# A change to a kernel

A Trainium2 kernel in raw Bass. Each change is traced through the code before it is run; then its result is given, and at the end why.

## The inputs

From the reference program:

~~~python
D_MODEL = 1024
BATCH = 1
SEQ = 512
DEPTH = 2
GRID_W = 64
CTX_LEN = 256
N_MIXERS = 2
N_MLA_LAYERS = (DEPTH + 1) // 2
N_GDN_LAYERS = DEPTH // 2
DEEPNORM_ALPHA = (2.0 * DEPTH) ** 0.25
DEEPNORM_BETA = (8.0 * DEPTH) ** -0.25
N_MOD = 6
LN_EPS = 1e-5
RMS_EPS = 1e-6
MLA_HEADS = D_MODEL // 128
MLA_Q_RANK = D_MODEL // 2
MLA_KV_RANK = D_MODEL // 4
MLA_NOPE = 128
MLA_ROPE = 64
MLA_V = 128
MLA_IN_W = MLA_Q_RANK + MLA_KV_RANK + MLA_ROPE
MLA_SCALE = (MLA_NOPE + MLA_ROPE) ** -0.5
Q_BLOCK = 128
ROPE_THETA = 10000.0
GDN_K_HEADS = D_MODEL // 128
GDN_V_HEADS = 2 * GDN_K_HEADS
GDN_DK = 128
GDN_DV = 128
GDN_KW = GDN_K_HEADS * GDN_DK
GDN_VW = GDN_V_HEADS * GDN_DV
GDN_QKV_W = 2 * GDN_KW + GDN_VW
GDN_IN_W = GDN_QKV_W + GDN_VW + 4 * GDN_V_HEADS
GDN_CONV = 5
CHUNK = 64
D_FF = int(math.ceil(8 * D_MODEL / 3 / 256)) * 256
N_MIXERS_2 = 3
EXPAND = 2
E_WIDTH = EXPAND * D_MODEL
HEAD_DIM = 128
N_Q_HEADS = E_WIDTH // HEAD_DIM
N_KV_HEADS = max(1, N_Q_HEADS // 4)
def setup_inputs(seed=0):
    out = dict(first_inputs(seed))
    for name, value in second_inputs(seed + 1).items():
        if name != "x":
            out[name + "_2"] = value
    return out
def setup_inputs(seed=0):
    import zlib
    import numpy as np
    out = dict(_drawn_inputs(seed))
    spreads = {}
    factors = {'ctx': 3.332,
     'b_mod': 6.288,
     'ln1_b': 4.061,
     'ln2_b': 3.774,
     'mla_q_norm': 8.0,
     'mla_kv_norm': 8.0,
     'gdn_norm': 8.0,
     'ctx_2': 8.0,
     'c_ctx_2': 5.061,
     'ada_b_2': 8.0,
     'attn_w_in_2': 2.947,
     'attn_sink_2': 8.0,
     's5_w_in_2': 4.284,
     's5_lam_re_2': 64.0,
     's5_lam_im_2': 64.0,
     's5_log_step_2': 64.0,
     's5_b_re_2': 64.0,
     's5_b_im_2': 64.0,
     's5_c_re_2': 64.0,
     's5_c_im_2': 64.0,
     's5_d_2': 4.739,
     's5_glu_w_2': 8.0,
     's5_glu_b_2': 64.0}
    for name, (base, spread) in spreads.items():
        noise = np.random.default_rng([zlib.crc32(name.encode()), seed]).standard_normal(out[name].shape)
        drawn = base * np.exp(spread * noise) if base else spread * noise
        out[name] = jnp.asarray(drawn.astype(out[name].dtype))
    for name, factor in factors.items():
        out[name] = (out[name] * factor).astype(out[name].dtype)
    return out
~~~

## The kernel

This version passes the check below. Parts that the changes do not touch are left out, as marked.

~~~python
import numpy as np
import concourse.bass as bass
from concourse import mybir
F32 = mybir.dt.float32
ACT = mybir.ActivationFunctionType
ALU = mybir.AluOpType
AX = mybir.AxisListType
D = 1024
LAT, CTX = 512, 256
T = LAT + CTX
KD = D // 128
GRID_W = 64
# ... lines 13 to 20 left out
LATS = ((0, 512),)
# ... lines 22 to 34 left out
PRODUCTS = [
    ("q_up", 4, 2), ("k_up", 2, 2), ("v_up", 2, 2), ("mla_out", 8, 2),
    ("ffn_in0", 8, 2), ("ffn_out0", KF, 1),
    ("gdn_q", 8, 2), ("gdn_kv", 8, 2), ("gdn_ba", 8, 1), ("gdn_z", 8, 2), ("gdn_out", 16, 1), ("ffn_in1", 8, 2), ("ffn_out1", KF, 1),
    ("att_qk", 8, 2), ("att_v", 8, 2), ("att_z", 8, 2), ("att_out", 16, 1),
    ("s5_in", 8, 2), ("s5_glu", 16, 1), ("s5_z", 8, 2), ("s5_out", 16, 1),
]
class Core:
    def __init__(self, nc, ins):
        self.nc, self.ins = nc, ins
        self.sems, self.live, self.spent = 0, [], []
        f = lambda name, *shape: nc.alloc_sbuf_tensor(name, [128, *shape], F32)
        self.hu = f("hu", 2, KD, T)
        self.h, self.u = self.hu[:, 0], self.hu[:, 1]
        self.ring = f("ring", 2, SLOT)
        self.tmp = f("tmp", 2, 2, T)
        self.mod = f("mod", 144, 4)
        self.vec = f("vec", ins["vecs"].shape[1])
# ... lines 53 to 55 left out
        self.fold = f("fold", 2, KD, 2)
# ... lines 57 to 59 left out
        self.spill = nc.dram_tensor("spill", (128, KD * T), F32, kind="Internal").ap().rearrange("p (k t) -> p k t", k=KD)
        self.area_size = (nc.sbuf_bytes_remaining // 4) - 40
        self.area = f("area", self.area_size)
        self.P = nc.alloc_psum_tensor("P", [128, 4, 1024], F32)
        self.ring_ready = [self.sem(f"ring_ready{s}") for s in range(2)]
        self.mm_done = self.sem("mm_done")
        self.live = []
# ... lines 67 to 72 left out
    def sem(self, name):
        self.sems += 1
        got = self.nc.alloc_semaphore(f"{name}_{self.sems}")
        self.live.append(got)
        return got
    def clear_sems(self):
        assert not self.spent
        self.spent, self.live = self.live, []
    def block(self):
        if self.spent:
            self.nc.clear_and_free_semaphores(self.spent)
            self.spent = []
# ... lines 85 to 97 left out
    def prefetch(self, sp, name):
# ... lines 99 to 102 left out
        at = self.first[order[i]]
        for g in range(min(2, self.ins["w_" + order[i]].shape[0])):
            sp.wait_ge(self.mm_done, at + g - 1)
# ... lines 106 to 108 left out
def stream(c, sp, name, ahead=True, more=None, flat=False):
    at, groups = c.first[name], c.ins["w_" + name].shape[0]
    def body(g, s, first):
        if not first:
            sp.wait_ge(c.mm_done, g + (at - 1))
# ... lines 114 to 121 left out
    if ahead:
        c.prefetch(sp, name)
class GdnQueries:
# ... lines 125 to 130 stand in the diff
        for g in range(2, self.groups):
            sp.wait_ge(c.mm_done, self.at + g - 1)
# ... lines 133 to 136 left out
    def tensor(self, pe):
        c, at, (a, b) = self.c, self.at, LATS[0]
        for g in range(self.groups):
# ... lines 140 to 142 left out
            if g >= 2:
                pe.wait_ge(self.act_done, g - 1)
            if g == 0:
# ... lines 146 to 157 stand in the diff
        self.head.scalar(eng)
        for g in range(self.groups):
            eng.wait_ge(c.mm_done, g + (self.at + 1))
# ... lines 161 to 167 stand in the diff
                self.late(g - 1)
    def scalar_last(self, eng):
        eng.wait_ge(self.vec_done, self.groups)
        self.late(self.groups - 1)
# ... lines 172 to 178 stand in the diff
        for g in range(self.groups - 1):
            self.conv(dve, g)
    def vector_last(self, dve):
        self.conv(dve, self.groups - 1)
def dense(c, name, x, segs, act, vec=None, act_frees=True, pool=None, vector=None, mods=None, late=None, pe_first=None, settle=None, head=None, start=None):
    nc = c.nc
    kt, per = c.shape_of(name)
    at, groups = c.first[name], c.ins["w_" + name].shape[0]
    act_done, vec_done = c.sem(name + "_act_done"), c.sem(name + "_vec_done")
    freed = act_done if act_frees else vec_done
    c.vec_done = vec_done
    with c.block() as block:
        @block.sync
        def _(sp):
            if start:
                start(sp)
            def more(sp, g):
# ... lines 196 to 278 left out
    for part, to in enumerate((cos, sin)):
        sp.dma_start(to, c.ins[tabs[0]][:, LAT * part:LAT * part + LAT]).then_inc(landed, 16)
def dense_tokens(c, name, x, width, out, turn, rope=None):
    nc = c.nc
    kt, _ = c.shape_of(name)
    at, groups = c.first[name], c.ins["w_" + name].shape[0]
    copied, partner, turned, kept, done, laid = (
        c.sem(f"{name}_{n}") for n in ("copied", "partner", "turned", "kept", "turn_done", "laid"))
# ... lines 287 to 290 left out
    with c.block() as block:
# ... lines 292 to 346 left out
        def _(dve):
            dve.wait_ge(landed, 48)
            for n in range(blocks):
# ... lines 350 to 352 left out
                nc.vector.tensor_tensor(c.tmp[:, n % 2, 0, 0:LAT], spare[n % 2], sin, ALU.mult).then_inc(turned, 1)
                dve.wait_ge(turned, n + 1)
                dve.wait_ge(kept, n + 1)
                nc.vector.tensor_tensor(y[:, n, 0:LAT], y[:, n, 0:LAT], c.tmp[:, n % 2, 0, 0:LAT], ALU.add).then_inc(done, 1)
def split(x, n):
    return x.rearrange("p (b m) -> p b m", b=2)[:, :, 0:n]
def split_flat(x):
# ... lines 360 to 367 stand in the diff
    at, groups = c.first[name], c.ins["w_" + name].shape[0]
    plain = 1 if head else 0
    sem = lambda what: c.sem(f"{name}_{what}")
    act_done, vec_done = sem("act_done"), sem("vec_done")
    freed = act_done if act_frees else vec_done
    c.vec_done = vec_done
# ... lines 374 to 376 left out
    mixed, whole = sem("mixed"), sem("whole")
    t1, t2, t3, t4 = sums
    e1, e5, e7 = parts
    b11, b12, b21, b22 = (x[:, q * i:q * i + q, n * j:n * j + n] for i in range(2) for j in range(2))
    wide = lambda slot, i: c.ring[:, slot, 128 * q * i:128 * q * (i + 1)].rearrange("p (a b) -> p a b", a=2)
# ... lines 382 to 392 stand in the diff
            if ahead:
                ahead.sync(sp)
            if start:
                start(sp)
            def more(sp, g):
# ... lines 398 to 475 left out
        def _(eng):
# ... lines 477 to 483 left out
            def finish(g, s, first):
                if plain and first and s == 0:
                    eng.wait_ge(c.mm_done, at + 1)
                else:
                    eng.wait_ge(whole, g + (1 - plain))
                if vec and not first:
                    eng.wait_ge(vec_done, g - 1)
                if norm and g >= 2:
                    eng.wait_ge(norm.gathered, 2 * g - 3)
                last = None
                for j in range(2):
                    last = act(g, j, tile(s, j), c.tmp[:, s, j, :]) or last
                last.then_inc(act_done, 1)
                if late and not (first and s == 0):
                    eng.wait_ge(vec_done, g)
                    late(g - 1)
            def body(g, s, first):
# ... lines 501 to 510 left out
                eng.wait_ge(seven_p, g + (1 - plain))
# ... lines 512 to 528 left out
                norm.scalar_last(eng, 0)
            for g in range(groups):
# ... lines 531 to 537 stand in the diff
            if late:
                eng.wait_ge(vec_done, groups)
                late(groups - 1)
        @block.vector
        def _(dve):
# ... lines 543 to 548 left out
            def sums_of(g, s, first):
                slot = (at + s) % 2
                a11, a12, a21, a22 = (wide(slot, i) for i in range(4))
                fresh = first and s == plain
                dve.wait_ge(c.ring_ready[slot], landed(g, s))
                if not fresh:
                    dve.wait_ge(s_used, g - plain)
# ... lines 556 to 579 left out
            def finish(g, s, first):
                if not (plain and first and s == 0):
                    dve.wait_ge(c.mm_done, g + (at + 1))
                    tt(bank(s, 1, 0), bank(s, 1, 0), e1, ALU.add).then_inc(whole, 1)
                if vec:
                    dve.wait_ge(act_done, g + 1)
                    last = None
                    for j in range(2):
                        last = vec(g, j, tile(s, j), c.tmp[:, s, j, :]) or last
                    last.then_inc(vec_done, 1)
# ... lines 590 to 612 left out
            def last_group(g, s):
# ... lines 614 to 625 left out
                dve.wait_ge(c.mm_done, at + g + 1)
                norm.add(dve, k + 1, 0, bank(s, 1, 0))
                dve.wait_ge(vec_done, g)
# ... lines 629 to 644 left out
            if norm:
                if mods:
# ... lines 647 to 658 stand in the diff
    cols = 128 * q
    at, w = c.first[name], c.ins["w_" + name]
    groups = w.shape[0] // 2
    zero, odd = at % 2, (at + 1) % 2
    sem = lambda what: c.sem(f"{name}_{what}")
    act_done, vec_done = sem("act_done"), sem("vec_done")
    c.vec_done = vec_done
# ... lines 666 to 668 left out
    a11_in, a21_in, mixed, whole = (sem(f) for f in ("a11_in", "a21_in", "mixed", "whole"))
    t1, t2, t3, t4 = sums
    e1, e5, e7 = parts
    s1, s2, s4 = three
# ... lines 673 to 679 stand in the diff
        def _(sp):
            if start:
                start(sp)
            for g in range(groups):
                if g:
# ... lines 685 to 691 left out
                    sp.wait_ge(c.mm_done, at + 2 * g - 1)
# ... lines 693 to 708 left out
        def _(pe):
# ... lines 710 to 717 left out
            for g in range(groups):
                if g:
                    pe.wait_ge(a11_in, 16 * g)
                else:
# ... lines 722 to 727 stand in the diff
                    pe.wait_ge(t1_made, len(t1))
# ... lines 729 to 743 left out
                product(bank(g, 0, 0), a12, rows(b21), False).then_inc(c.mm_done, 1)
# ... lines 745 to 748 left out
                pe.sem_inc(c.mm_done, 1)
            if norm:
                pe.wait_ge(act_done, groups - 1)
                norm.sums(pe, (0, (2, 2)), (1, (3, 3)))
        @block.scalar
        def _(eng):
            copy = lambda o, i: nc.scalar.activation(o, i, ACT.Copy)
            def finish(g):
                eng.wait_ge(whole, g + 1)
                if vec and g >= 2:
                    eng.wait_ge(vec_done, g - 1)
# ... lines 760 to 769 stand in the diff
                if norm and g == 2:
                    if back:
                        eng.wait_ge(back, 16)
                    norm.prescale(eng, 2 * groups - 2)
                eng.wait_ge(one_p, g + 1)
                copy(e1, bank(g, 0, 0)).then_inc(one_k, 1)
# ... lines 776 to 799 left out
        def _(dve):
            tt = nc.vector.tensor_tensor
            def spread(runs, a, b, made, wait=None):
                k = 0
                for r in runs:
                    m = r.shape[1]
                    pick = lambda y: y[:, k:k + m, :] if not isinstance(y, list) else y[0][:, k:k + m, :]
                    tt(r, pick(a), pick(b), ALU.subtract).then_inc(made, 1)
                    k += m
# ... lines 809 to 815 stand in the diff
                    dve.wait_ge(a21_in, 16 * g)
                    dve.wait_ge(five_p, g)
# ... lines 818 to 826 stand in the diff
                    dve.wait_ge(c.ring_ready[zero], tile_in(0))
# ... lines 828 to 896 left out
            if mods:
                mods.finish(dve)
            if norm:
                last_group(groups - 1)
# ... lines 901 to 907 stand in the diff
        (self.squared, self.gathered, self.scaled, self.grown, self.squared_last, self.heaped, self.gathered_last, self.folded,
# ... lines 909 to 918 stand in the diff
    def part(self, hf):
# ... lines 920 to 923 left out
    def square(self, act, g):
        act.wait_ge(self.c.vec_done, g + 1)
        self.c.nc.scalar.activation(self.c.tmp[:, g % 2, :, 0:self.width], self.c.h[:, 2 * g:2 * g + 2, 0:self.width], ACT.Square
                                    ).then_inc(self.squared, 1)
    def gather(self, eng, tt, g):
        a, b = (self.c.tmp[:, g % 2, j, 0:self.width] for j in range(2))
        more = self.more[:, 0:self.width]
        eng.wait_ge(self.squared, g + 1)
        if g == 0:
            tt(more, a, b, ALU.add).then_inc(self.gathered, 1)
            return
        eng.wait_ge(self.gathered, 2 * g - 1)
        tt(more, more, a, ALU.add).then_inc(self.gathered, 1)
        eng.wait_ge(self.gathered, 2 * g)
        tt(more, more, b, ALU.add).then_inc(self.gathered, 1)
# ... lines 939 to 943 left out
        mods = lambda at: c.mod[:, at:at + KD, self.fold[0]:self.fold[0] + e]
        gain, shift = (c.vec[:, VEC_AT[x]:VEC_AT[x] + KD] for x in (self.gain, self.shift))
# ... lines 946 to 973 left out
        more = self.more[:, a:b]
# ... lines 975 to 1008 left out
        mean, square, root = (self.c.token[:, n, 0:self.tiles] for n in range(3))
# ... lines 1010 to 1023 left out
    def __init__(self, c, name, norm, gain, shift, parts, ctx=None, to=None):
        self.c, self.norm, self.width, self.gain, self.shift, self.parts, self.ctx = c, norm, norm.width, gain, shift, parts, ctx
        self.unit, self.arrive, self.got, self.settled = (c.sem(f"{name}_{n}") for n in ("unit", "arrive", "got_ctx", "settled"))
        self.to = c.h if to is None else to
# ... lines 1028 to 1035 left out
        h, V, norm = self.c.h, self.c.nc.vector, self.norm
# ... lines 1037 to 1058 left out
    def scalar(self, act):
        c = self.c
        if self.ctx is not None:
            act.wait_ge(self.got, 16)
        for k in range(KD):
            act.wait_ge(self.unit, k + 1)
            for e, (a, b) in enumerate(self.parts):
                last = c.nc.scalar.activation(c.u[:, k, a:b], c.h[:, k, a:b], ACT.Identity, scale=self.scale(e, k), bias=self.bias(e, k))
            if self.ctx is not None:
                scale, add = self.ctx
                last = c.nc.scalar.activation(c.u[:, k, LAT:T], c.h[:, k, LAT:T], ACT.Identity, scale=scale(k), bias=add(k))
            last.then_inc(self.arrive, 1)
def settle_norm(c, head, done=None):
# ... lines 1072 to 1094 left out
class Again:
    def __init__(self, c, name, scale, add):
        self.c, self.scale, self.add = c, scale, add
        self.arrive = c.sem(name + "_arrive")
    def scalar(self, act):
        c = self.c
        for k in range(KD):
            c.nc.scalar.activation(c.u[:, k, 0:LAT], c.h[:, k, 0:LAT], ACT.Identity, scale=self.scale(k), bias=self.add(k)
                                   ).then_inc(self.arrive, 1)
    def vector(self, dve):
        pass
def attention(c, name, rounds, per, window, q, k, v, out, at, scale, rope=None, sink=None, pool_work=None):
    nc = c.nc
    ahead, slots = 4, 5
# ... lines 1109 to 1129 left out
    width = lambda n: 128 * len(units[n][3])
# ... lines 1131 to 1136 left out
    with c.block() as block:
# ... lines 1138 to 1165 left out
                last.then_inc(sem["turned"], 1)
# ... lines 1167 to 1187 left out
                    act.wait_ge(sem["turned"], n - slots + 1)
# ... lines 1189 to 1191 left out
                act.wait_ge(sem["turned"], n + 1)
# ... lines 1193 to 1207 left out
        def _(dve):
# ... lines 1209 to 1231 left out
            def finish(n):
                dve.wait_ge(sem["prob"], n + 1)
                nc.vector.reciprocal(small[:, n % slots, 6:7], small[:, n % slots, 2:3]).then_inc(sem["inv"], 1)
# ... lines 1235 to 1247 left out
def gdn_scratch(c):
    dram = lambda name, *shape: c.nc.dram_tensor(name, shape, F32, kind="Internal").ap()
    c.gdn = {"nt": dram("gdn_nt", 16, 128, 1536), "at": dram("gdn_at", 8, 4, 128, 512), "kt": dram("gdn_kt", 8, 128, 768),
# ... lines 1251 to 1259 stand in the diff
        for t in range(6):
            for k in range(KD):
                last = c.nc.tensor.matmul(self.pba[:, t, :], c.u[:, k, 128 * t:128 * t + 128], c.ring[:, slot, 64 * k:64 * k + 64],
                                          start=k == 0, stop=k == KD - 1)
        last.then_inc(c.mm_done, 1)
    def keep(self, act):
        act.wait_ge(self.c.mm_done, self.first + 1)
        self.c.nc.scalar.activation(self.ba[:, :, :], self.pba, ACT.Copy)
def gdn_prepare(c, qkv, cols, at):
# ... lines 1269 to 1272 left out
    N = 6 * 32
    masks = qkv[:, 4:7, LAT:T]
    shift = qkv[:, 7, LAT:T]
# ... lines 1276 to 1281 left out
    rs = c.u[:, :, :].rearrange("p a b -> p (a b)")
    stat = c.stat[:, :, :].rearrange("p a b -> p (a b)")
    rsq = lambda i: rs[:, 1280 * (i % 4):1280 * (i % 4) + 1280]
    PF = c.P[:, :, :].rearrange("p a b -> p (a b)")
    sums = [PF[:, 1536 * n:1536 * n + T + LAT] for n in range(2)]
    pba, pg = PF[:, 3072:3072 + 384].rearrange("p (t n) -> p t n", t=6), PF[:, 3584:3584 + 4 * 96]
# ... lines 1288 to 1417 left out
def gdn_heads(c, qkv, cols, at, gain):
# ... lines 1419 to 1421 left out
    tmp = c.tmp[:, :, :, :].rearrange("p a b c -> p (a b c)")
    cut = lambda x, a, n: x[:, a:a + n]
# ... lines 1424 to 1441 left out
    NB = [cut(ring, 1024 * n, 1024)[0:96].rearrange("p (r c) -> p r c", r=32) for n in range(2)]
# ... lines 1443 to 1449 left out
    ms, rs = c.view(at + 3328, 8), c.view(at + 3336, 8)
# ... lines 1451 to 1454 left out
    PF = c.P[:, :, :].rearrange("p a b -> p (a b)")
    bank = lambda n, w=512, o=0: PF[:, 512 * n + o:512 * n + o + w]
# ... lines 1457 to 1476 left out
    chain, turned = sem("solve"), sem("solved")
    zeroed, h_back = sem("zeroed"), sem("h_back")
# ... lines 1479 to 1481 left out
    msq, mean, root, inv, unit, turn_o, kept_o, made = (
        sem(n) for n in ("msq", "mean", "root", "inv", "unit", "turn_o", "kept_o", "made"))
# ... lines 1484 to 2050 left out
    used = [0] * len(spaces)
# ... lines 2052 to 2124 left out
def s5_mixer(c):
    nc = c.nc
    NB, H, CH, CX = 16, 8, S5_CHUNKS, S5_CTX
    CL = CH - CX
    at = c.first["s5_in"]
# ... lines 2130 to 2133 left out
    rest = 2 * S5_HALF
# ... lines 2135 to 2145 left out
    NF = 14
    turn = [x for b in range(NB - NF) for x in (("y", b), ("k", NF + b))] + [("y", b) for b in range(NB - NF, NB)]
# ... lines 2148 to 2159 left out
    bank = lambda n: c.P[:, n // 2, 512 * (n % 2):512 * (n % 2) + 512]
# ... lines 2161 to 2163 left out
    parted, cleared, apart_used = S("parted"), S("cleared"), S("apart_used")
    spilled, const, skipped, in_kept, b_done, b_kept, chain, reloaded = (
        S(n) for n in ("spilled", "const", "skipped", "in_kept", "b_done", "b_kept", "chain", "reloaded"))
# ... lines 2167 to 2522 left out
CONDS = 34 * T
MOD_SLOT = 28160
# ... lines 2525 to 2551 left out
    before = [sum(len(mod_conds(m)) for m in range(lo, n)) for n in range(lo, hi + 1)]
# ... lines 2553 to 2558 left out
    def vector(eng):
        for n in range(lo, hi):
            i = n - lo
            eng.wait_ge(landed[i % len(slots)], 16 * (i // len(slots) + 1))
            for k, cc in enumerate(mod_conds(n)):
                if i or k:
                    eng.wait_ge(made, before[i] + k)
                mod_product(c, n, cc, slots[i % len(slots)], junk).then_inc(made, 1)
        mod_finish(c, eng, lo, hi, made, before[-1])
    return pool, vector
class ModStream:
    def __init__(self, c, name, lo, groups, fresh=None, hold=None, each=2):
        self.c, self.lo, self.groups, self.fresh, self.hold, self.each = c, lo, groups, fresh, hold, each
        self.landed = [c.sem(f"{name}_mod_landed{s}") for s in range(2)]
        self.made, self.ready = c.sem(name + "_mod_made"), c.sem(name + "_mod_ready")
        self.slots = [c.view(MOD_SLOT, D), c.stat[:, :, :].rearrange("p a b -> p (a b)")[:, 0:D]]
        self.count = 0
# ... lines 2576 to 2601 left out
    def finish(self, dve):
        mod_finish(self.c, dve, self.lo, self.lo + self.each * self.groups, self.made, self.count)
# ... lines 2604 to 2608 left out
VEC_AT = {}
# ... lines 2610 to 2614 left out
def opening(c, lat, k_rope):
# ... lines 2616 to 2620 left out
    conds = c.view(CONDS, 2, D)
    first_w = [c.view(D * n, D) for n in range(16)]
    junk = flat(c.stat[:, :, :])[:, 0:D]
    tmp = c.tmp[:, :, :, :].rearrange("p a b c -> p (a b c)")
    weights = [c.ring[:, n % 2, 1024 * (n // 2):1024 * (n // 2) + 1024] for n in range(4)] + [tmp[:, 1024 * n:1024 * n + 1024] for n in range(3)]
    sq = [c.stat[:, 0, :], c.stat[:, 1, :], c.view(MOD_SLOT, T), c.view(24832, T)]
    rs = [c.view(19 * T, T), c.view(20 * T, T)]
    base, eps = c.view(25600, 16), c.eps[:, 0:1]
    N, K = 128, S5_POW
# ... lines 2630 to 2640 left out
    turned = take(16, N)
# ... lines 2642 to 2708 left out
            def tile(n, segs=BOTH):
                pe.wait_ge(w_in[n], 16)
                pe.wait_ge(kept, n - 3)
                for a, b in segs:
                    for k in range(KD):
                        last = mmul(c.P[:, n - 4, a:b], weights[n][:, 128 * k:128 * k + 128], u[:, k, a:b], start=k == 0, stop=k == KD - 1)
                if segs[-1][1] == T:
                    last.then_inc(mm, 1)
# ... lines 2717 to 2888 left out
def program(nc, ins, out):
    c = Core(nc, ins)
    P = c.P
    act_fn, vec_fn = nc.scalar.activation, nc.vector
    h, u, area = c.h, c.u, c.view
    vcol = lambda name: (lambda k: c.vec[:, VEC_AT[name] + k:VEC_AT[name] + k + 1])
# ... lines 2895 to 2901 stand in the diff
        def act(g, j, ps, tmp):
            if sums and len(conds) == 1:
                return act_fn(split_tile(tmp[:, 0:LAT].unsqueeze(1)), split(ps, LAT // 2), ACT.Copy,
                              scale=c.mod[:, bass.ds(g * per + (j + gate), 1), conds[0]:conds[0] + 1].rearrange("p a b -> p (a b)"))
            if sums:
                for cc, (a, b), at_ in ((conds[0], (0, 384), 0), (conds[0], (384, LAT), 512), (conds[1], (LAT, T), 640)):
                    last = act_fn(tmp[:, a:b], ps[:, at_:at_ + b - a], ACT.Copy,
                                  scale=c.mod[:, bass.ds(g * per + (j + gate), 1), cc:cc + 1].rearrange("p a b -> p (a b)"))
                return last
            for cc, (a, b) in zip(conds, ((0, LAT), (LAT, T))):
                last = act_fn(tmp[:, a:b], ps[:, a:b], ACT.Copy, scale=c.mod[:, bass.ds(g * per + (j + gate), 1), cc:cc + 1].rearrange("p a b -> p (a b)"))
            return last
        def vec(g, j, ps, tmp):
            w = T if len(conds) > 1 else LAT
            hk, heap = h[:, one(g * per + j), 0:w], c.heap[:, 0:w].unsqueeze(1)
            if back and isinstance(g, int) and g + j == 0:
                vec_fn.wait_ge(h_back, 16)
            vec_fn.scalar_tensor_tensor(out=hk, in0=hk, scalar=ALPHA, in1=tmp[:, 0:w].unsqueeze(1), op0=ALU.mult, op1=ALU.add
                                        ).then_inc(mixed, 1)
            vec_fn.wait_ge(mixed, g * per + (j + 1))
            if isinstance(g, int) and g + j == 0:
                last = vec_fn.tensor_copy(heap, hk)
            else:
                if j:
                    vec_fn.wait_ge(heaped, g + 1)
                else:
                    vec_fn.wait_ge(c.vec_done, g)
                last = vec_fn.tensor_tensor(heap, heap, hk, ALU.add)
            if j < per - 1:
                last.then_inc(heaped, 1)
# ... lines 2932 to 2938 stand in the diff
        w = T if len(conds) > 1 else LAT
        def act(g, j, ps, tmp):
            return act_fn(tmp[:, 0:w], ps[:, 0:w], ACT.Silu if j == 0 else ACT.Copy)
        def vec(g, j, ps, tmp):
            if j == 0:
                return None
            other = c.tmp[:, g_slot[0], 0, 0:w]
            return vec_fn.tensor_tensor(hidden[:, one(g), 0:w], other.unsqueeze(1), tmp[:, 0:w].unsqueeze(1), ALU.mult)
# ... lines 2947 to 2958 left out
        def product_split(g, j, ps, tmp):
# ... lines 2960 to 2962 left out
            if spill and g == KF - KD:
                vec_fn.wait_ge(spill[1], 16)
            return vec_fn.tensor_tensor(split_tile(hidden[:, one(g), 0:w]), split_tile(pairs_first[0][:, 0:w].unsqueeze(1)),
# ... lines 2966 to 2974 stand in the diff
        return [area(at + n * i, n) for i in range(3)]
    def cut(x, at, q, n):
        return x[:, at:at + q * n].rearrange("p (k t) -> p k t", t=n)
    flat_u = u.rearrange("p k t -> p (k t)")
    def three_in_u(q):
        return [flat_u[:, T + 128 * q * n:T + 128 * q * (n + 1)] for n in range(3)]
    def parts_in_stat(n):
        return [flat_stat[:, n * i:n * i + n] for i in range(3)]
# ... lines 2983 to 2986 left out
        def vec(g, j, ps, tmp):
            d = dst[:, one(g * 2 + j), 0:2 * n]
            return vec_fn.tensor_tensor(d, d, tmp[:, 0:2 * n].unsqueeze(1), ALU.mult)
# ... lines 2990 to 2994 left out
        def vec(g, j, ps, tmp):
            d = dst[:, one(g * 2 + j), 0:w]
            return vec_fn.tensor_tensor(d, d, tmp[:, 0:w].unsqueeze(1), ALU.mult)
# ... lines 2998 to 3003 left out
    early = mod_stage(c, "q_up", 16, 36, mod_slots, flat_stat[:, 0:D])
    dense(c, "q_up", lat, BOTH, lambda g, j, ps, tmp: act_fn(q_all[:, one(g * 2 + (j + 1)), :], ps[:, 0:T].unsqueeze(1), ACT.Copy),
          pool=early[0], vector=early[1], settle=lambda sp: sp.wait_ge(c.s5_stored, 48))
    late = mod_stage(c, "k_up", 36, 42, mod_slots, flat_stat[:, 0:D])
# ... lines 3008 to 3022 left out
    norm = Norm(c, "ln1_0", T, 16, (0, 1), u[:, 7, :], "ln1_g0", "ln1_b0", 24, (0, 1))
# ... lines 3024 to 3027 left out
    def make_norm(*which, **more):
        def make():
            c.clear_sems()
            norms[:] = [Norm(c, *which, **more)]
            norms[0].ctx_in = c.sem("ctx_in")
            return norms[0]
        return make
    aside = hidden[:, KF - KD:KF, :]
    head = Head(c, "ln1_0", norm, vcol("ln1_g0"), vcol("ln1_b0"), BOTH, to=aside)
    spilled = c.sem("ffn_in0_spilled")
    flat_h = h.rearrange("p k t -> p (k t)")
    sums = [flat_h[:, 1536 * n:1536 * n + 1536].rearrange("p (k t) -> p k t", k=4) for n in range(3)]
    three = [flat_h[:, 4608 + 512 * n:5120 + 512 * n].rearrange("p (a b) -> p a b", a=2) for n in range(3)]
    def put_aside(sp):
        sp.wait_ge(head.settled, 1)
        sp.dma_start(c.spill, aside).then_inc(spilled, 16)
    feed_forward(0, (0, 1), BOTH, hidden,
                 (lambda pool: s5_tables(c, pool, [area(KF * T, 7840)], 3, 8), None),
                 mods=ModStream(c, "ffn_in0", 50, KF, each=1), head=head,
                 sums=([sums[0], sums[1], u[:, 0:4, T // 2:T], sums[2]], three),
# ... lines 3048 to 3054 stand in the diff
    at = 32 * T
    cols = area(at, 8, 6, 6, 2, 2) if False else None
    cols_flat = area(at, 1152)
# ... lines 3058 to 3061 left out
    def convolved(first, segs):
        w = segs[-1][1]
        tapped = c.sem(f"gdn_tapped{first}")
        def raw_rows(g, j, ps, tmp):
# ... lines 3066 to 3068 left out
        def short_conv(g, j, ps, tmp):
# ... lines 3070 to 3084 left out
        def silu(g):
# ... lines 3086 to 3088 left out
    raw_rows, short_conv, silu = convolved(0, LATS)
    spilled = c.sem("gdn_q_spilled")
    def put_aside(sp):
        sp.wait_ge(head.settled, 1)
        sp.dma_start(c.spill[:, :, 0:LAT], h[:, :, 0:LAT]).then_inc(spilled, 16)
    queries = GdnQueries(c, u, raw_rows, short_conv, silu, head, put_aside)
# ... lines 3095 to 3101 stand in the diff
    gdn_prepare(c, qkv, cols, at)
    gdn_heads(c, qkv, cols, at, c.vec[:, VEC_AT["gdn_norm"]:VEC_AT["gdn_norm"] + 1])
    c.clear_sems()
# ... lines 3105 to 3121 stand in the diff
    head.got = norm.ctx_in
    qk = area(0, 20, T)
    v2 = area(20 * T, 6, 512)
# ... lines 3125 to 3136 left out
    attention(c, "att", 4, 4, True,
# ... lines 3138 to 3140 left out
              out=lambda i, j, t: qk[:, i * 4 + j, 128 * t:128 * t + 128],
              at=24 * T, scale=ATT_SCALE,
# ... lines 3143 to 3152 stand in the diff
    p, y5 = area(0, 16, LAT), area(S5_HALF, 16, LAT)
    def glu_act(g, j, ps, tmp):
        at = VEC_AT["s5_glu_b"] + 2 * g + j
# ... lines 3156 to 3158 left out
    dense_big(c, "s5_glu", p, LAT // 2, glu_act, [[area(20480 + 2048 * n, 8, 256)] for n in range(4)], parts_in_stat(LAT // 2),
# ... lines 3160 to 3169 stand in the diff
    b = w.reshape(k // 128, 128, n // (per * width), per, width)
    return np.ascontiguousarray(b.transpose(2, 1, 3, 0, 4)).reshape(n // (per * width), 128, -1)
# ... lines 3172 to 3179 left out
    for name, width, half in (("mla", 64, 16), ("att", 128, 32)):
# ... lines 3181 to 3196 left out
    before, after, open_ = np.where(b >= a, 0, -1e30), np.where(b <= a, 0, -1e30), np.zeros((128, 128))
# ... lines 3198 to 3243 left out
    vec = {"sink": np.broadcast_to(x["attn_sink_2"][0], (128, 16)), "c": columns(x["c"][0]), "c_ctx": columns(x["c_ctx"]),
           "c_2": columns(x["c_2"][0]), "c_ctx_2": columns(x["c_ctx_2"]), "mla_q_norm": columns(x["mla_q_norm"][0]),
           "mla_kv_norm": columns(x["mla_kv_norm"][0]), "gdn_norm": columns(x["gdn_norm"][0]), "s5_d": columns(x["s5_d_2"][0]),
           "s5_glu_b": columns(x["s5_glu_b_2"][0])}
# ... lines 3248 to 3265 left out
~~~

## The check

Each version is built for the chip and then run in the instruction-level simulator with its race detector on. The run must end, and the outputs must be finite and agree with the reference within bounds. A version can fail by a data race, a semaphore race, a deadlock, NaN or inf, wrong values, a read of memory that it has not written, or a refusal by the build. The simulator fills memory that was never written with NaN and refuses most reads of bytes that still belong to an earlier tile. The race detector takes semaphore waits and drains, with what follows from them, as order. Queue order serves between TensorE's matmuls and transposes, except in the row-tile case below; on another engine it does not order a compute instruction's write after an earlier compute instruction's read, whatever the distance. It also counts as data races, when nothing orders them, two engines on one PSUM bank and 32-partition quadrant, reads included; two matmuls from different row tiles of one tiling mode into one bank and quadrant; and two Pool instructions in which different Q7 cores both read or both write the same 16 partitions, the cores being counted from each operand's start partition. A wait on an engine's compute instruction covers its earlier compute instructions. Most reads of SBUF or PSUM bytes last written under another tensor's name are refused, padding included.

## Change 1, to the kernel above

~~~diff
--- before.py
+++ after.py
@@ -125,6 +125,7 @@
     def __init__(self, c, x, act, vec, late, head, aside):
         self.c, self.x, self.act, self.vec, self.late, self.head, self.aside = c, x, act, vec, late, head, aside
         self.at, self.groups = c.first["gdn_q"], 4
+        self.turned = 1 - head.norm.turn
         self.act_done, self.vec_done = c.sem("gdn_q_act_done"), c.sem("gdn_q_vec_done")
     def sync(self, sp):
         c = self.c
@@ -146,12 +147,12 @@
                 for k in range(KD):
                     pe.wait_ge(self.head.arrive, k + 1)
                     for j in range(2):
-                        last = c.nc.tensor.matmul(c.P[:, 2 + j, a:b], w(j, k), self.x[:, k, a:b], start=k == 0, stop=k == KD - 1,
+                        last = c.nc.tensor.matmul(c.P[:, 2 * self.turned + j, a:b], w(j, k), self.x[:, k, a:b], start=k == 0, stop=k == KD - 1,
                                                   skip_group_check=True)
             else:
                 for j in range(2):
                     for k in range(KD):
-                        last = c.nc.tensor.matmul(c.P[:, 2 - 2 * (g % 2) + j, a:b], w(j, k), self.x[:, k, a:b], start=k == 0, stop=k == KD - 1)
+                        last = c.nc.tensor.matmul(c.P[:, 2 * ((g + self.turned) % 2) + j, a:b], w(j, k), self.x[:, k, a:b], start=k == 0, stop=k == KD - 1)
             last.then_inc(c.mm_done, 1)
     def scalar(self, eng):
         c = self.c
@@ -161,7 +162,7 @@
             if g >= 2:
                 eng.wait_ge(self.vec_done, g - 1)
             for j in range(2):
-                last = self.act(g, j, c.P[:, 2 - 2 * (g % 2) + j, :], c.tmp[:, g % 2, j, :])
+                last = self.act(g, j, c.P[:, 2 * ((g + self.turned) % 2) + j, :], c.tmp[:, g % 2, j, :])
             last.then_inc(self.act_done, 1)
             if g:
                 eng.wait_ge(self.vec_done, g)
@@ -172,7 +173,7 @@
     def conv(self, dve, g):
         dve.wait_ge(self.act_done, g + 1)
         for j in range(2):
-            last = self.vec(g, j, self.c.P[:, 2 - 2 * (g % 2) + j, :], self.c.tmp[:, g % 2, j, :])
+            last = self.vec(g, j, self.c.P[:, 2 * ((g + self.turned) % 2) + j, :], self.c.tmp[:, g % 2, j, :])
         last.then_inc(self.vec_done, 1)
     def vector(self, dve):
         self.head.vector(dve)
@@ -360,8 +361,29 @@
     return x.rearrange("p (b m) -> p b m", b=2)
 def split_tile(x):
     return x.rearrange("p o (b m) -> p (o b) m", b=2)
+class Rest:
+    def __init__(self, c, act, vec, tile, corner, e1, groups, plain, at, whole, act_done, vec_done, freed):
+        self.c, self.act, self.vec, self.tile, self.corner, self.e1 = c, act, vec, tile, corner, e1
+        self.groups, self.plain, self.at = groups, plain, at
+        self.whole, self.act_done, self.vec_done, self.freed = whole, act_done, vec_done, freed
+    def mix(self, dve):
+        dve.wait_ge(self.c.mm_done, self.at + self.groups)
+        self.c.nc.vector.tensor_tensor(self.corner, self.corner, self.e1, ALU.add).then_inc(self.whole, 1)
+    def scalar(self, eng):
+        g, s, last = self.groups - 1, (self.groups - 1) % 2, None
+        eng.wait_ge(self.whole, self.groups - self.plain)
+        for j in range(2):
+            last = self.act(g, j, self.tile(s, j), self.c.tmp[:, s, j, :]) or last
+        last.then_inc(self.act_done, 1)
+    def vector(self, dve):
+        g, s, last = self.groups - 1, (self.groups - 1) % 2, None
+        dve.wait_ge(self.act_done, self.groups)
+        for j in range(2):
+            last = self.vec(g, j, self.tile(s, j), self.c.tmp[:, s, j, :]) or last
+        last.then_inc(self.vec_done, 1)
+        dve.wait_ge(self.vec_done, self.groups)
 def dense_seven(c, name, x, n, act, sums, parts, vec=None, act_frees=True, pool=None, mods=None, late=None, head=None,
-                ready=None, start=None, settle=None, three=None, over=False, after=None, ahead=None, norm=None):
+                ready=None, start=None, settle=None, three=None, over=False, after=None, ahead=None, norm=None, defer=False):
     nc = c.nc
     kt, _ = c.shape_of(name)
     q = kt // 2
@@ -382,11 +404,14 @@
     s1, s2, s4 = three or (c.ring[:, 0, 2048:2560].rearrange("p (a b) -> p a b", a=2),
                            c.ring[:, 1, 2048:2560].rearrange("p (a b) -> p a b", a=2), c.ring[:, :, 2560:2816])
     col = lambda a, k: a[:, k // 2, 128 * (k % 2):128 * (k % 2) + 128]
-    turned = 1 if ahead or isinstance(head, Head) else 0
+    source = ahead.head if ahead else head if isinstance(head, Head) else None
+    turned = 1 - source.norm.turn if source else 0
     eight_p = sem("p8") if norm else None
     tile = lambda s, j: c.P[:, 2 * (s ^ turned) + j, :]
     bank = lambda s, j, h: tile(s, j)[:, 512 * h:512 * h + n]
     landed = lambda g, s: (g - s) * 8 + 16 * ((at + s) // 2 + 1)
+    if defer:
+        c.rest = Rest(c, act, vec, tile, bank((groups - 1) % 2, 1, 0), e1, groups, plain, at, whole, act_done, vec_done, freed)
     with c.block() as block:
         @block.sync
         def _(sp):
@@ -531,7 +556,7 @@
                 body(g, g % 2, g < 2)
             if norm:
                 last_group()
-            else:
+            elif not defer:
                 finish(groups - 1, (groups - 1) % 2, groups <= 2)
             if after:
                 after.keep(eng)
@@ -647,12 +672,13 @@
                     mods.finish(dve)
                 last_group(groups - 1, (groups - 1) % 2)
             else:
-                finish(groups - 1, (groups - 1) % 2, groups <= 2)
+                if not defer:
+                    finish(groups - 1, (groups - 1) % 2, groups <= 2)
                 if mods:
                     mods.finish(dve)
 def tiles_of(runs):
     return [r[:, i, :] for r in runs for i in range(r.shape[1])]
-def dense_big(c, name, x, n, act, sums, parts, three, vec=None, pool=None, mods=None, ready=None, start=None, norm=None, back=None):
+def dense_big(c, name, x, n, act, sums, parts, three, vec=None, pool=None, mods=None, ready=None, start=None, norm=None, back=None, rest=None, turn=0):
     nc = c.nc
     kt, _ = c.shape_of(name)
     q = kt // 2
@@ -673,7 +699,7 @@
     b11, b12, b21, b22 = (x[:, q * i:q * i + q, n * j:n * j + n] for i in range(2) for j in range(2))
     a11, a12 = c.ring[:, zero, 0:cols], c.ring[:, zero, cols:2 * cols]
     a21, a22 = c.ring[:, odd, 0:cols], c.ring[:, odd, cols:2 * cols]
-    bank = lambda g, j, h: c.P[:, 2 * (g % 2) + j, 512 * h:512 * h + n]
+    bank = lambda g, j, h: c.P[:, 2 * ((g + turn) % 2) + j, 512 * h:512 * h + n]
     tile_in = lambda t: 16 * ((at + t) // 2 + 1)
     with c.block() as block:
         @block.sync
@@ -722,6 +748,8 @@
                     pe.wait_ge(c.ring_ready[zero], tile_in(0))
                 if g >= 2:
                     pe.wait_ge(act_done, g - 1)
+                elif g and rest:
+                    pe.wait_ge(rest.freed, rest.groups)
                 product(bank(g, 0, 0), a11, rows(b11), True).then_inc(one_p, 1)
                 pe.wait_ge(s_made, 4 * g + 1)
                 if g == 0:
@@ -760,10 +788,12 @@
                 if norm and g >= 2:
                     eng.wait_ge(norm.gathered, 2 * g - 3)
                 for j in range(2):
-                    last = act(g, j, c.P[:, 2 * (g % 2) + j, :], c.tmp[:, g % 2, j, :])
+                    last = act(g, j, c.P[:, 2 * ((g + turn) % 2) + j, :], c.tmp[:, g % 2, j, :])
                 last.then_inc(act_done, 1)
             if mods:
                 mods.conditions(eng)
+            if rest:
+                rest.scalar(eng)
             for g in range(groups):
                 if g:
                     finish(g - 1)
@@ -809,7 +839,7 @@
             def finish(g):
                 dve.wait_ge(act_done, g + 1)
                 for j in range(2):
-                    last = vec(g, j, c.P[:, 2 * (g % 2) + j, :], c.tmp[:, g % 2, j, :])
+                    last = vec(g, j, c.P[:, 2 * ((g + turn) % 2) + j, :], c.tmp[:, g % 2, j, :])
                 last.then_inc(vec_done, 1)
             for g in range(groups):
                 if g:
@@ -818,9 +848,13 @@
                 elif ready:
                     ready(dve)
                 if g == 0:
+                    if rest:
+                        rest.mix(dve)
                     spread(t1, b12, b11, t1_made)
                 dve.wait_ge(c.ring_ready[odd], tile_in(2 * g + 1))
                 tt(s1, a21, a22, ALU.add).then_inc(s_made, 1)
+                if g == 0 and rest:
+                    rest.vector(dve)
                 if g == 0:
                     dve.wait_ge(t1_made, len(t1))
                     spread(t3, b22, b12, t3_made)
@@ -901,7 +935,8 @@
             else:
                 finish(groups - 1)
 class Norm:
-    def __init__(self, c, name, width, gate, conds, more, gain=None, shift=None, base=None, fold=(), pooled=True):
+    def __init__(self, c, name, width, gate, conds, more, gain=None, shift=None, base=None, fold=(), pooled=True, turn=0):
+        self.turn = turn
         self.c, self.width, self.n, self.gate, self.conds, self.more = c, width, width // 2, gate, conds, more
         self.gain, self.shift, self.base, self.fold, self.pooled = gain, shift, base, fold, pooled
         self.tiles = width // 128
@@ -909,10 +944,10 @@
          self.meaned, self.summed, self.moment, self.rooted, self.spread, self.mean_kept, self.centred, self.pooled_out) = (
             c.sem(f"{name}_{n}") for n in ("squared", "gathered", "scaled", "grown", "squared_last", "heaped", "gathered_last", "folded",
                                            "meaned", "summed", "moment", "rooted", "spread", "mean_kept", "centred", "pool_centred"))
-        self.mean = split(c.P[:, 0, :], self.n)
-        self.rs = c.P[:, 1, :].rearrange("p (b m) -> p b m", b=2)[:, :, 64:64 + self.n]
+        self.mean = split(c.P[:, 2 * turn, :], self.n)
+        self.rs = c.P[:, 2 * turn + 1, :].rearrange("p (b m) -> p b m", b=2)[:, :, 64:64 + self.n]
         self.kept = split_flat(c.stat[:, 0, 0:width])
-        self.token_mean, self.token_square = c.P[:, 1, 0:self.tiles], c.P[:, 1, 8:8 + self.tiles]
+        self.token_mean, self.token_square = c.P[:, 2 * turn + 1, 0:self.tiles], c.P[:, 2 * turn + 1, 8:8 + self.tiles]
         self.by_pool = (3, 5, 7)
     def row(self, k):
         return split_flat(self.c.h[:, k, 0:self.width])
@@ -1251,9 +1286,9 @@
              "nb": dram("gdn_nb", 8, 2, 2, 6, 4, 1024), "xa": dram("gdn_xa", 8, 2, 2, 6, 4, 1024),
              "xb": dram("gdn_xb", 8, 2, 2, 6, 4, 1024)}
 class Gates:
-    def __init__(self, c, at):
+    def __init__(self, c, at, turned):
         self.c, self.ba, self.first = c, c.view(at, 6, 64), c.first["gdn_ba"]
-        self.pba = c.P[:, 2, 0:384].rearrange("p (t n) -> p t n", t=6)
+        self.pba = c.P[:, 2 * turned, 0:384].rearrange("p (t n) -> p t n", t=6)
     def products(self, pe):
         c, slot = self.c, self.first % 2
         pe.wait_ge(c.ring_ready[slot], 16 * (self.first // 2 + 1))
@@ -2895,7 +2930,7 @@
     flat_stat = c.stat[:, :, :].rearrange("p a b -> p (a b)")
     def modcol(base, cond_):
         return lambda k: c.mod[:, base + k, cond_:cond_ + 1]
-    def residual(name, x, gate, conds, segs, pool=None, mods=None, back=None, sums=None, parts=None, three=None, norm=None, begin=None):
+    def residual(name, x, gate, conds, segs, pool=None, mods=None, back=None, sums=None, parts=None, three=None, norm=None, begin=None, rest=None, turn=0):
         per = 2 if three else c.shape_of(name)[1]
         mixed, heaped = c.sem(name + "_mixed"), c.sem(name + "_heaped")
         h_back = c.sem(name + "_h_back")
@@ -2932,7 +2967,7 @@
             return last
         if three:
             dense_big(c, name, x, segs[-1][1] // 2, act, sums, parts, three, vec, pool=pool, mods=mods, start=begin or back and (lambda sp: back(sp, h_back)),
-                      norm=norm, back=back and h_back)
+                      norm=norm, back=back and h_back, rest=rest, turn=turn)
         else:
             dense_seven(c, name, x, T // 2, act, sums, parts, vec, mods=mods, norm=norm)
     def feed_forward(layer, conds, segs, hidden, pools=(None, None), mods=None, head=None, sums=None, spill=None, outs=None, norm=None, early=None):
@@ -2966,9 +3001,9 @@
                                         split(ps, n), ALU.mult)
         parts = [c.tmp[:, 0, 1, 0:n], c.tmp[:, 1, 1, 0:n], c.tmp[:, 0, 1, n:2 * n]]
         dense_seven(c, f"ffn_in{layer}", u, n, gate_split, sums[0], parts, product_split, act_frees=False, pool=pools[0], mods=mods,
-                    head=head, three=sums[1], over=layer == 0, settle=spill and spill[0])
+                    head=head, three=sums[1], over=layer == 0, settle=spill and spill[0], defer=True)
         residual(f"ffn_out{layer}", hidden, layer * 48 + 40, conds, segs, pool=pools[1], back=spill and spill[2], sums=outs and outs[0],
-                 parts=parts_in_stat(w // 2), three=outs and outs[1], norm=norm and norm(), begin=early)
+                 parts=parts_in_stat(w // 2), three=outs and outs[1], norm=norm and norm(), begin=early, rest=c.rest, turn=1)
     def sums_at(at, q, n):
         return [area(at + q * n * i, q, n) for i in range(4)]
     def parts_at(at, n):
@@ -3048,7 +3083,7 @@
                  spill=(put_aside, spilled, lambda sp, back: sp.dma_start(h, c.spill).then_inc(back, 16)),
                  outs=([[area(KF * T, 11, 384)], [area(KF * T + 4224, 11, 384)], [hidden[:, 0:11, 384:768]],
                         [area(KF * T + 8448, 10, 384), cut(flat_u, T + 4224, 1, 384)]], three_in_u(11)),
-                 norm=make_norm("ln2_0", T, 40, (0, 1), u[:, 7, :], "ln2_g0", "ln2_b0", 48, (0, 1)))
+                 norm=make_norm("ln2_0", T, 40, (0, 1), u[:, 7, :], "ln2_g0", "ln2_b0", 48, (0, 1), turn=1))
     norm = norms[0]
     head = Head(c, "ln2_0", norm, vcol("ln2_g0"), vcol("ln2_b0"), BOTH)
     qkv = area(0, 32, T)
@@ -3095,7 +3130,7 @@
     raw_rows, short_conv, silu = convolved(8, BOTH)
     flat_h = h.rearrange("p k t -> p (k t)")
     sums = [flat_h[:, 1536 * n:1536 * n + 1536].rearrange("p (k t) -> p k t", k=4) for n in range(4)]
-    dense_seven(c, "gdn_kv", u, T // 2, raw_rows, sums, parts_at(34 * T, T // 2), short_conv, late=silu, after=Gates(c, at),
+    dense_seven(c, "gdn_kv", u, T // 2, raw_rows, sums, parts_at(34 * T, T // 2), short_conv, late=silu, after=Gates(c, at, queries.turned),
                 ahead=queries, ready=lambda eng: eng.wait_ge(spilled, 16))
     gdn_scratch(c)
     c.clear_sems()
@@ -3105,17 +3140,17 @@
     o_gdn = qkv[:, 16:32, :]
     act, vec = silu_split(o_gdn, LAT // 2)
     dense_seven(c, "gdn_z", u, LAT // 2, act, sums_at(0, 4, LAT // 2), parts_at(6 * T, LAT // 2), vec,
-                mods=ModStream(c, "gdn_z", 72, 8, fresh=0), head=Again(c, "gdn_z", modcol(56, 0), modcol(48, 0)))
+                mods=ModStream(c, "gdn_z", 72, 8, fresh=0), head=Again(c, "gdn_z", modcol(56, 0), modcol(48, 0)), defer=True)
     norm = Norm(c, "ln1_1", LAT, 64, (0,), u[:, 7, :], "ln1_g1", "ln1_b1", 72, (0,))
     residual("gdn_out", o_gdn, 48 + 16, (0,), LATS, mods=ModStream(c, "gdn_out", 88, 4), parts=parts_at(12 * T, LAT // 2),
-             sums=[[area(2048 * n, 8, 256)] for n in range(4)], three=three_in_u(8), norm=norm)
+             sums=[[area(2048 * n, 8, 256)] for n in range(4)], three=three_in_u(8), norm=norm, rest=c.rest)
     head = Head(c, "ln1_1", norm, vcol("ln1_g1"), vcol("ln1_b1"), LATS)
     feed_forward(1, (0,), LATS, hidden, (None, lambda pool: s5_tables(c, pool, [area(KF * T, 7840)], 8, 10)),
                  mods=ModStream(c, "ffn_in1", 96, KF, fresh=1, hold=head.unit), head=head,
                  sums=([hidden[:, 4 * n:4 * n + 4, LAT:T] for n in range(4)], [hidden[:, 16 + 2 * n:18 + 2 * n, LAT:T] for n in range(3)]),
                  outs=([[hidden[:, 0:11, LAT:T]], [hidden[:, 11:22, LAT:T]], [hidden[:, 0:11, 256:512]],
                         [cut(flat_u, T + 4224, 4, 256), area(24800, 5, 256), cut(flat_stat, T, 2, 256)]], three_in_u(11)),
-                 norm=make_norm("ln2_1", LAT, 88, (0,), area(MOD_SLOT, LAT), "ln2_g1", "ln2_b1", 96, (2,), pooled=False),
+                 norm=make_norm("ln2_1", LAT, 88, (0,), area(MOD_SLOT, LAT), "ln2_g1", "ln2_b1", 96, (2,), pooled=False, turn=1),
                  early=lambda sp: sp.dma_start(h[:, :, LAT:T], ins["ctx_2"].rearrange("p (k t) -> p k t", k=KD)).then_inc(norms[0].ctx_in, 16))
     norm = norms[0]
     head = Head(c, "ln2_1", norm, vcol("ln2_g1"), vcol("ln2_b1"), LATS, (modcol(104, 3), modcol(96, 3)))
@@ -3143,10 +3178,10 @@
               sink=c.vec[:, VEC_AT["sink"]:VEC_AT["sink"] + 16],
               pool_work=lambda pool: s5_tables(c, pool, [area(21120, 7840)], 13, 16))
     act, vec = silu_split(qk, T // 2)
-    dense_seven(c, "att_z", u, T // 2, act, sums_at(27 * T, 4, T // 2), parts_at(35 * T, T // 2), vec)
+    dense_seven(c, "att_z", u, T // 2, act, sums_at(27 * T, 4, T // 2), parts_at(35 * T, T // 2), vec, defer=True)
     norm = Norm(c, "ln_2_0", T, 112, (2, 3), area(18432, T), "ln_g_20", "ln_b_20", 120, (2, 3))
     residual("att_out", qk, 96 + 16, (2, 3), BOTH, parts=parts_in_stat(T // 2), three=three_in_u(8),
-             sums=[[area(20160, 8, 384)], [area(23232, 8, 384)], [qk[:, 0:8, 384:768]], [cut(flat_u, T + 3072, 6, 384), area(26304, 2, 384)]], norm=norm)
+             sums=[[area(20160, 8, 384)], [area(23232, 8, 384)], [qk[:, 0:8, 384:768]], [cut(flat_u, T + 3072, 6, 384), area(26304, 2, 384)]], norm=norm, rest=c.rest)
     settle_norm(c, Head(c, "ln_2_0", norm, vcol("ln_g_20"), vcol("ln_b_20"), BOTH))
     c.clear_sems()
     reloaded = s5_mixer(c)
@@ -3160,10 +3195,10 @@
               [area(8192 + 1024 * n, 1024) for n in range(3)], glu_vec)
     act, vec = silu_split(y5, LAT // 2)
     dense_seven(c, "s5_z", u, LAT // 2, act, sums_at(0, 4, LAT // 2), parts_at(4096, LAT // 2), vec,
-                ready=lambda eng: eng.wait_ge(reloaded, 32))
+                ready=lambda eng: eng.wait_ge(reloaded, 32), defer=True)
     norm = Norm(c, "ln_2_1", LAT, 136, (2,), u[:, 7, :])
     residual("s5_out", y5, 120 + 16, (2,), LATS, parts=parts_in_stat(LAT // 2), three=three_in_u(8),
-             sums=[[area(20480 + 2048 * n, 8, 256)] for n in range(4)], norm=norm)
+             sums=[[area(20480 + 2048 * n, 8, 256)] for n in range(4)], norm=norm, rest=c.rest)
     settle_norm(c, Last(c, "ln_2_1", norm, vcol("ln_g_21"), vcol("ln_b_21"), LATS), (out.rearrange("p (k t) -> p k t", k=KD), c.sem("stored")))
 def blocks(w, per, width=128):
     k, n = w.shape
~~~

### Trace

1. Hunks in order.
- `GdnQueries`: `self.turned = 1 - head.norm.turn` selects its PSUM tiles in the matmuls, `scalar` and `conv`.
- New class `Rest`: `mix`, `scalar` and `vector` hold the last group's corner add, evacuation and product. They use `whole`, `act_done` and `vec_done` of the earlier `dense_seven`.
- `dense_seven`: `turned` comes from the norm, and `defer` builds `c.rest` and skips the last `finish` on ScalarE and VectorE.
- `dense_big`: takes `rest` and `turn`, rotates `bank`, adds a PE wait on `rest.freed`, and calls `rest.scalar`, `rest.mix` and `rest.vector`.
- `Norm`: takes `turn`, and moves mean, rs and the token columns to tiles `2 * turn` and `2 * turn + 1`.
- `Gates`: takes `turned`.
- `residual` forwards `rest` and `turn`. `feed_forward` defers ffn_in and passes `turn=1`.
- The ln2 norms get `turn=1`. gdn_z, att_z and s5_z defer into gdn_out, att_out and s5_out.

2. PSUM tiles for layer 0. The ln1_0 norm has turn 0, so ffn_in0 has `turned` = 1 and slot s occupies tiles `2 * (s ^ 1) + j`. D_FF is 11 * 256 = 2816, so KF = 22, and the two halves in 256-column groups give 22 groups. The last is g=21, s=1, in tiles 0 and 1. Is that overwritten by ffn_out0? With turn 1 its group 0 goes to `2 * ((0 + 1) % 2)`, tiles 2 and 3. Group 1 goes to tiles 0 and 1 behind `pe.wait_ge(rest.freed, rest.groups)`. The bank choice is disjoint, and the new wait is meant to guard the reuse.

3. Norm after ffn_out0. It has 1024 / 256 = 4 groups, and g=3 lands in tiles 0 and 1. The norm with turn 1 uses tiles 2 and 3, where g=2 was, behind `pe.wait_ge(act_done, groups - 1)`. Those agree. The following `GdnQueries` has turned = 0: g=0 uses tiles 0 and 1, g=1 uses 2 and 3, and g=3 uses 2 and 3. gdn_kv, with turned = 0, starts in tiles 0 and 1. It has 3072 / 256 = 12 groups and ends at g=11 in tiles 2 and 3, while `Gates` writes `c.P[:, 0, 0:384]`. No overlap with the last tile is introduced.

4. gdn_z to gdn_out. `Again` is not a `Head`, so `source` is None and turned is 0. It has 8 groups, with g=7 in tiles 2 and 3. gdn_out has turn 0, so its g=0 uses tiles 0 and 1. att_z and s5_z have the same parity provided their last group is odd: 2048 / 256 = 8 groups, so it is. These agree.

5. Data that the deferred product supplies. Does t1 read the row that is still missing? ffn_out0 has q = 11 and `spread(t1, b12, b11, t1_made)` reads k = 0..10. The deferred row is k = 21, first needed by `spread(t3, b22, b12, t3_made)`, which follows `rest.vector(dve)`. That method ends with `dve.wait_ge(self.vec_done, self.groups)`, so the same-engine read would have its wait.

6. The corner add. `mix` waits on `mm_done >= at + groups`, then adds `e1`. For ffn_in0, `e1` is `c.tmp[:, 0, 1, 0:n]`. The next e1 lies in stat, and the deferred evacuation writes slot 1 of tmp, so e1 is not overwritten before use by the printed lines. Operands are one PSUM tensor and one SBUF tensor, as the Trainium skill's VectorE limit on PSUM inputs asks ("PSUM — Partial Sum Buffer").

7. The lifetime of the semaphores in `Rest`. ffn_in0 creates `whole`, `act_done` and `vec_done` with `c.sem`, which does `self.live.append(got)`. The next statement in `feed_forward` is the residual call with `norm=norm and norm()`. That calls `make`, whose first line is `c.clear_sems()`: `self.spent, self.live = self.live, []`. Does this catch the handed-over semaphores? `dense_seven` has already returned and nothing removes them from `live`, so all of them are now in `spent`. `rest=c.rest` passes the same objects on. `ring_ready` and `mm_done` are spared, since `Core.__init__` resets `live` after making them.

8. When the clear takes place. `dense_big` allocates its own semaphores, then enters `with c.block() as block:`. `block` runs `if self.spent: self.nc.clear_and_free_semaphores(self.spent)` before the new block's instructions. So ffn_in0's `whole`, `act_done` and `vec_done` are zero when ffn_out0's engines start. Formerly each was finished with inside ffn_in0's own block, which made this harmless. Now the count must survive and does not.

9. Values for ffn_in0, groups = 22, plain = 1. At the end of its block `whole` has one increment for each of g = 1..20, which is 20, and `act_done` and `vec_done` have 21. After the clear all are 0. In ffn_out0:
- VectorE `rest.mix`: `mm_done` is persistent and reaches its target, and the add raises `whole` from 0 to 1.
- ScalarE `rest.scalar`: `eng.wait_ge(self.whole, self.groups - self.plain)` asks for 22 - 1 = 21. Nothing else in this block increments that `whole`; the new block's `whole` is a different object.
- VectorE `rest.vector`: waits `act_done >= 22`, which ScalarE never raises.
- TensorE: group 1 waits `rest.freed >= 22`. Since `act_frees=False`, that is `vec_done`, now 0.
Could an unseen re-add keep the old counts? Nothing printed in `make`, `Rest` or `block` exempts them, so all three engines stay blocked.

10. Could another outcome come first? The names allocated for ffn_out0 come before the free inside `c.block()`, so they do not take the freed numbers. The layer 0 ffn_out pool is None, so no table work allocates more inside the block. Whether the builder rejects use of a freed semaphore is not shown. A value race would need a competing increment on these objects, and none is printed.

11. Other sites. gdn_z, att_z and s5_z build their norms with plain `Norm(...)` and no `clear_sems` before the residual, so their counts persist: `whole` needs 8 - 1 = 7 for gdn_z, reached by the mix. Only the two feed-forward layers clear in between, and layer 0 is met first.

12. Weighing: tile rotation and data order close, while the semaphore clear between ffn_in0 and ffn_out0 is certain on every schedule. The forecast is a hang in ffn_out0, with ScalarE waiting for 21 on a semaphore that reaches only 1. A builder refusal of a freed semaphore is the lesser possibility.

Verdict before the run: it deadlocks (chance of passing: 4 in 100).

### Result

The version failed with a semaphore race.

~~~text
SemaphoreRace: DVE (I-5597) increments semaphore 126:ffn_in0_whole_167 from 0 to 1 but is not ordered after Pool (I-5072), which cleared it: on hardware the increment may land before that and be discarded.
~~~

## Trying a fix

Steps 7 and 8 found it: `clear_sems` spends ffn_in0's handed-over semaphores. Pool's I-5072 clears 126, `ffn_in0_whole_167`; DVE's I-5597, `rest.mix`, then raises it from 0 to 1, unordered. A pending `Rest` must keep `whole`, `act_done` and `vec_done` through that clear, then release them.

~~~diff
--- before.py
+++ after.py
@@ -43,5 +43,5 @@
     def __init__(self, nc, ins):
         self.nc, self.ins = nc, ins
-        self.sems, self.live, self.spent = 0, [], []
+        self.sems, self.live, self.spent, self.rest = 0, [], [], None
         f = lambda name, *shape: nc.alloc_sbuf_tensor(name, [128, *shape], F32)
         self.hu = f("hu", 2, KD, T)
@@ -78,5 +78,7 @@
     def clear_sems(self):
         assert not self.spent
-        self.spent, self.live = self.live, []
+        held = [self.rest.whole, self.rest.act_done, self.rest.vec_done] if self.rest else []
+        self.spent = [s for s in self.live if not any(s is h for h in held)]
+        self.live = held
     def block(self):
         if self.spent:
@@ -686,4 +688,5 @@
     at, w = c.first[name], c.ins["w_" + name]
     groups = w.shape[0] // 2
+    c.rest = None
     zero, odd = at % 2, (at + 1) % 2
     sem = lambda what: c.sem(f"{name}_{what}")
~~~

The three counts survive: `mix` raises `whole` from 20 to 21, and `act_done` and `vec_done` reach 22. The residual call reads `c.rest` before `dense_big` drops it, so the next clear frees them after their last use. Three semaphores stay allocated longer, which should fit. The larger risk is a second fault hidden so far, in a left-out line that still assumes the old PSUM tiles or `vec_done`. Success is more likely than not. Chance of passing: 70 in 100.

The patched version passed the check.

The run confirms the repair in the simulator, race detector included; the patched version was not run on a chip. The patch cures the fault: the three semaphores stay uncleared until `Rest` is done, with no wait added and the deferral kept. The price is three semaphores allocated for longer. Layer 1 takes the same path through `make` and is mended by the same lines; no hunk was tested alone.

## Why change 1 failed

The deciding rule comes from the message: an increment that is to count after a clear of its semaphore must be ordered after that clear, or it may be discarded. In the first passing kernel the same clear was harmless, because all increments and waits on these semaphores belonged to ffn_in0's own block. A chip can be harmed too: if the clear lands first, `whole` cannot reach the count that ScalarE awaits, and if it lands after the increment, it may wipe the increment out. The hang itself was not run.

The trace in hindsight. Steps 7 to 9 found the clear, and their counts (22 groups, 20 increments, a wait for 21) hold. The order of failure went wrong in step 8, which put the clear "before the new block's instructions" without asking what orders Pool's clear before DVE's increment. Step 10 then claimed that "A value race would need a competing increment on these objects"; an increment unordered with a clear is already a semaphore race. Step 9's conclusion that three engines stay blocked likewise assumes that the clear lands before the increment: in the other order `whole` goes from 20 to 21, and ScalarE may see it.

In `mix`, the only wait before `.then_inc(self.whole, 1)` is `dve.wait_ge(self.c.mm_done, self.at + self.groups)`. That semaphore is persistent and the awaited count comes from the matmuls of ffn_in0, so the wait says nothing about the clear. This increment needs nothing from the starved wait for 21, so the race is met before the hang. Step 12 called the clear certain, forecast the hang with only a builder refusal as an alternative, and omitted the race. The passing patched version shows no second fault under this check.

To carry over. When a change carries a semaphore from one block into the next, check every clear between its creation and its last use, both for lost counts and for whether the first later increment is ordered after the clear. The unordered increment can be reported before the hang that the lost count would cause.
